# A change to a kernel

A Trainium2 kernel in raw Bass. Each change is traced through the code before it is run; then its result is given, and at the end why.

## The inputs

From the reference program:

~~~python
D_MODEL = 1024
BATCH = 1
SEQ = 256
DEPTH = 2
GRID_W = 64
CTX_LEN = 256
ATTN_HEADS = 4
ATTN_HEAD_DIM = 64
ATTN_V_DIM = 2 * ATTN_HEAD_DIM
ATTN_WIDTH = ATTN_HEADS * ATTN_V_DIM
QK_WIDTH = ATTN_HEADS * 2 * ATTN_HEAD_DIM
POOL_WINDOWS = (2, 4, 8, 16)
POOL_WIDTH = D_MODEL // 4
POOL_GROUP = POOL_WIDTH // len(POOL_WINDOWS)
CONV_WIDTH = D_MODEL // 4
CONV_KERNEL = 31
CONV_PAD = CONV_KERNEL // 2
MIX_WIDTH = ATTN_WIDTH + POOL_WIDTH + CONV_WIDTH
IN_WIDTH = 2 * QK_WIDTH + ATTN_WIDTH + POOL_WIDTH + 2 * CONV_WIDTH
SPLITS = (QK_WIDTH, 2 * QK_WIDTH, 2 * QK_WIDTH + ATTN_WIDTH,
          2 * QK_WIDTH + ATTN_WIDTH + POOL_WIDTH,
          2 * QK_WIDTH + ATTN_WIDTH + POOL_WIDTH + CONV_WIDTH)
FFN_HIDDEN = ((8 * D_MODEL + 3 * 256 - 1) // (3 * 256)) * 256
ROPE_THETA = 10000.0
EPS = 1e-6
BLOCK_Q = 128
DEPTH_2 = 1
HEAD_DIM = 64
BRANCH_WIDTH = D_MODEL // 2
N_BRANCHES = 4
Q_BLOCK = 128
FOX_HEADS = BRANCH_WIDTH // HEAD_DIM
LRU_BLOCKS = 8
LRU_C = 8.0
def setup_inputs(seed=0):
    out = dict(first_inputs(seed))
    for name, value in second_inputs(seed + 1).items():
        if name != "x":
            out[name + "_2"] = value
    return out
def setup_inputs(seed=0):
    import zlib
    import numpy as np
    out = dict(_drawn_inputs(seed))
    spreads = {}
    factors = {'norm1_g': 7.964,
     'q_norm_g': 8.0,
     'k_norm_g': 8.0,
     'lambda_q1': 5.216,
     'lambda_k1': 8.0,
     'subln_g': 64.0,
     'pool_scale': 8.0,
     'conv_dw_b': 64.0,
     'conv_ln_g': 64.0,
     'conv_ln_b': 64.0,
     'norm2_g': 6.312,
     'b_forget_2': 24.464,
     'qn_a_2': 200.0,
     'kn_a_2': 200.0,
     'conv_b_2': 200.0,
     'b_rg_a_2': 200.0,
     'b_rg_x_2': 200.0,
     'qn_c_2': 64.0,
     'kn_c_2': 64.0,
     'cmp_pos_2': 64.0,
     'ln_v_g_2': 64.0,
     'b_spatial_2': 25.584,
     'lambda_q2': 8.0,
     'lambda_k2': 8.0,
     'norm_g_2': 5.6,
     'conv_w_2': 54.784,
     'w_rg_a_2': 64.0,
     'w_rg_x_2': 64.0,
     'lru_lambda_2': 64.0,
     'cmp_k_w1_2': 8.0,
     'cmp_k_w2_2': 8.0,
     'cmp_v_w1_2': 8.0,
     'cmp_v_w2_2': 8.0}
    for name, (base, spread) in spreads.items():
        noise = np.random.default_rng([zlib.crc32(name.encode()), seed]).standard_normal(out[name].shape)
        drawn = base * np.exp(spread * noise) if base else spread * noise
        out[name] = __import__('jax').numpy.asarray(drawn.astype(out[name].dtype))
    for name, factor in factors.items():
        out[name] = (out[name] * factor).astype(out[name].dtype)
    return out
~~~

## The kernel

This version passes the check below. Parts that the changes do not touch are left out, as marked.

~~~python
import math
from contextlib import ExitStack
import numpy as np
import concourse.bass as bass
from concourse import mybir
ACT = mybir.ActivationFunctionType
ALU = mybir.AluOpType
AX = mybir.AxisListType
F32 = mybir.dt.float32
F32R = mybir.dt.float32r
P = 128
D = 1024
KC = D // P
S = 256
T = 2 * S
DEPTH = 2
HEADS = 4
DH = 64
FFN = 2816
FC = FFN // P
TAPS = 31
PAD = TAPS // 2
EPS = 1e-6
THETA = 10000.0
GRID_W = 64
WINDOWS = (2, 4, 8, 16)
UPAD = 8
LRU_C = 8.0
NH2 = 8
CMP_BLOCK, CMP_STRIDE = 32, 16
NCMP = (S - CMP_BLOCK) // CMP_STRIDE + 1
MASKED = -1e30
BLK = 8
SLOT = BLK * P
RAW = 4
SPLIT = 4
QK = 512
IN_Q, IN_K, IN_V, IN_UP, IN_A, IN_B = 0, 512, 1024, 1536, 1792, 2048
W2 = 512
Z = {}
# ... lines 41 to 46 left out
Z_WIDTH = _at
GATE_ROW = 32
def stream_order():
    def layer(l):
        a = [(f"q{c}", 8) for c in range(4)] + [(f"k{c}", 8) for c in range(4)] + [("v", 32)]
        a += [(n, 8) for n in ("up0", "up1", "cb0", "ca0", "cb1", "ca1")]
        b = [(f"wo{d}", 8) for d in range(8)]
        for j in range(FC):
            b += [(f"g{j}", 8), (f"u{j}", 8)]
        b += [(f"fo{d}", FC) for d in range(8)]
        return [(f"{n}.{l}", k) for n, k in a], [(f"{n}.{l}", k) for n, k in b]
    def mod(l, lo, hi):
        return [(f"mod{g}.{l}", 32) for g in range(lo, hi)]
    a0, b0 = layer(0)
# ... lines 61 to 68 left out
    def cols(w, c, k=KC):
        return np.ascontiguousarray(w[:, c:c + P]).reshape(k, P, P)
    def wide(w, c, n):
        return w[:, c:c + n].reshape(KC, P, n // P, P).transpose(0, 2, 1, 3).reshape(-1, P, P)
# ... lines 73 to 103 left out
        elif n in ("va", "vd"):
# ... lines 105 to 109 left out
        elif n in ("kcc", "vcc"):
            parts.append(cols(z[n], 0))
        elif n in ("ks0", "kw0"):
# ... lines 113 to 120 left out
def columns():
    at, out = 0, {}
    for n, w in (("c", 2 * KC), ("n1", 16), ("n2", 16), ("bmod", 96), ("qg", 2), ("kg", 2), ("la", 4), ("lb", 4),
                 ("sub", 2), ("ps", 4), ("cw", 4 * TAPS), ("cb", 4), ("lg", 4), ("lb2", 4),
                 ("ng2", 8), ("bf", 1), ("qna", 1), ("kna", 1), ("qnc", 1), ("knc", 1), ("w4", 16), ("b4", 4),
                 ("bra", 4), ("brx", 4), ("lam", 4), ("lnv", 4), ("pos", CMP_BLOCK)):
        out[n] = (at, w)
        at += w
    return out, at
def const_columns():
    at, out = 0, {}
    for n, w in (("ident", P), ("ones", P), ("blk", P), ("rot", P), ("cos", S), ("sin", S), ("icnt", 2 * S), ("pair", 2)):
        out[n] = (at, w)
        at += w
    first = at
    for n, w in (("cmask", 384), ("tril", P), ("cmpm", 2 * 16), ("cmp01", 2 * 16), ("ones2", S)):
        out[n] = (at, w)
        at += w
    return out, at, first
def shape_constants():
    cc, width, _ = const_columns()
    c = np.zeros((P, width), np.float32)
    def put(n, v):
        c[:, cc[n][0]:cc[n][0] + cc[n][1]] = v.reshape(P, -1)
# ... lines 145 to 153 left out
    half = DH // 2
# ... lines 155 to 159 left out
    icnt = np.zeros((P, 2, S))
    for g, w in enumerate(WINDOWS):
        n = np.clip(t + w - w // 2, 0, S) - np.clip(t - w // 2, 0, S)
        icnt[g % 2 * DH:g % 2 * DH + DH, g // 2] = 1.0 / n
# ... lines 164 to 174 left out
def parameter_columns(i):
    pc, width = columns()
    c = np.zeros((P, width), np.float32)
    def put(n, v, rows=P):
        a, w = pc[n]
        c[:rows, a:a + w] = v
    def feat(v, k):
        return np.asarray(v).reshape(-1, k, P).transpose(2, 0, 1).reshape(P, -1)
# ... lines 183 to 186 left out
    put("qg", np.tile(i["q_norm_g"], 2).T)
    put("kg", np.tile(i["k_norm_g"], 2).T)
# ... lines 189 to 198 left out
    for n, k in (("qna", "qn_a_2"), ("kna", "kn_a_2"), ("qnc", "qn_c_2"), ("knc", "kn_c_2")):
        put(n, np.tile(i[k], 2).T)
# ... lines 201 to 206 left out
    put("pos", np.tile(i["cmp_pos_2"][0].T, (2, 1)))
    return c
def block_diagonal(w):
    n = len(w) // 2
    out = np.zeros((P, n, P), np.float32)
    for g in range(2 * n):
        a = g % 2 * DH
        out[a:a + DH, g // 2, a:a + DH] = w[g]
    return out
EXTRA = {"rg_ws": (0, 2048), "bs": (2048, 512), "w1k": (2560, 4096), "w1v": (6656, 4096), "w2": (10752, 128)}
def extra_weights(i):
    def w1(w):
        return np.tile(w.reshape(CMP_BLOCK, DH, P).transpose(1, 0, 2).reshape(DH, -1), (2, 1))
    bs = np.repeat(i["b_spatial_2"][0].reshape(4, 2, P).transpose(1, 0, 2), DH, axis=0)
    return np.concatenate([
        block_diagonal(i["w_rg_a_2"][0]).reshape(P, -1), block_diagonal(i["w_rg_x_2"][0]).reshape(P, -1),
        i["w_spatial_2"][0].transpose(2, 0, 1).reshape(P, -1), bs.reshape(P, -1),
        w1(i["cmp_k_w1_2"][0]), w1(i["cmp_v_w1_2"][0]), i["cmp_k_w2_2"][0], i["cmp_v_w2_2"][0]], axis=1)
class Counts:
    def __init__(self, nc, ctx, known):
        self.nc, self.ctx, self.known = nc, ctx, known
        self.sems, self.n, self.found = {}, {}, {}
    def sem(self, name):
        if name not in self.sems:
            self.sems[name] = self.ctx.enter_context(self.nc.semaphore(name))
        return self.sems[name]
    def tick(self, name, *products, by=1):
        self.n[name] = self.n.get(name, 0) + by
        for p in products:
            assert p not in self.found, p
            self.found[p] = (name, self.n[name])
        return self.sem(name), by
    def at(self, product):
        name, n = self.known.get(product, self.found.get(product, ("unknown", 1)))
        assert not self.known or product in self.known, product
        return self.sem(name), n
def program(nc, io, known):
    pc, _ = columns()
    cc, NCONST, NFIRST = const_columns()
    NPAR = columns()[1]
    order = stream_order()
    with ExitStack() as ctx:
        counts = Counts(nc, ctx, known)
        tick, at = counts.tick, counts.at
        first, size, whole = {}, {}, {}
        b = 0
        for name, k in order:
            first[name], size[name] = b, k
            b += k
            whole[name] = b // BLK
        NSLOT = b // BLK
        groups = [name for name, _ in order]
        before = dict(zip(groups[1:], groups[:-1]))
        by_pool = set()
        for name in groups:
            n, _, l = name.partition(".")
            slots = range(first[name] // BLK, -(-(first[name] + size[name]) // BLK))
            if n[0] in "qk" and l == "0":
                by_pool.update(slots)
            elif n[:3] == "mod" or n[0] in "qk" or n[:2] == "br":
                by_pool.update(s for s in slots if s % 2)
        BASE = 16512
        state = [BASE]
        def place(name, shape, dt=F32):
            t = nc.alloc_sbuf_tensor_at(name, shape, dt, offset=state[0])
            state[0] += -(-4 * int(np.prod(shape[1:])) // 32) * 32
            return t
        XT = place("XT", [P, KC, T])
        AH_AT = state[0]
        AH = place("AH", [P, KC, T], F32R)
        AL = place("AL", [P, KC, T], F32R)
        RAWW = place("RAWW", [P, RAW, SLOT])
        WH = place("WH", [P, SPLIT, SLOT], F32R)
        WL = place("WL", [P, SPLIT, SLOT], F32R)
        CST_AT = state[0]
        CST = place("CST", [P, NFIRST])
        PAR_AT = state[0]
        PAR = place("PAR", [P, NPAR])
        PW_AT = state[0]
        PW = place("PW", [P, 2 * DEPTH, P])
        CT = place("CT", [P, KC, 2])
        C4 = place("C4", [P, KC, 4], F32R)
        MOD = place("MOD", [P, DEPTH, 48, 2])
        A1 = place("A1", [P, DEPTH, 2, KC, 2])
        SM = place("SM", [P, 256])
        SQ = place("SQ", [P, 2, T])
        RS = place("RS", [P, T])
        RR = place("RR", [P, T])
        TF = place("TF", [P, 2, T])
        REGION = state[0]
        HIDH = place("HIDH", [P, FC, T], F32R)
        HIDL = place("HIDL", [P, FC, T], F32R)
        assert state[0] <= 229376, state[0]
        END = state[0]
        state[0] = REGION
        QKN = place("QKN", [P, 8, T])
        VT = place("VT", [P, 4, 512])
        PX = place("PX", [P, 2, 2, T])
        AA = place("AA", [P, 2, T])
        AT = place("AT", [P, 2, T])
        ON = place("ON", [P, 4, 512])
        MIX = place("MIX", [P, KC, T])
        CP = place("CP", [P, 2, 2, S + 2 * PAD])
        CV = place("CV", [P, 2, T])
        UP = place("UP", [P, 2, 2, S + 2 * UPAD])
        PL = place("PL", [P, 2, T])
        QG = place("QG", [P, 2, T])
        ends = [state[0]]
        state[0] = REGION + 4 * (8 * T + 4 * 512)
        WA = place("WA", [P, 2, 2, S + 2 * UPAD])
        SGB = place("SGB", [P, 2, T])
        assert state[0] <= REGION + 4 * (8 * T + 4 * 512 + 8 * T)
        state[0] = REGION
        QN = place("QN", [P, 14, S])
        VA = place("VA", [P, 2, W2])
        VSW = place("VSW", [P, 2, 256])
        G = place("G", [P, 16, S])
        Y_AT = state[0]
        Y = place("Y", [P, 16, S])
        SG_AT = state[0]
        SG = place("SG", [P, 32, S])
        NS = place("NS", [P, 2, 384])
        CT2 = place("GT", [P, 64])
        ends.append(state[0])
        state[0] = REGION
        MH = place("MH", [P, KC, S], F32R)
        ML = place("ML", [P, KC, S], F32R)
        assert state[0] <= REGION + 4 * (14 * S + 2 * W2 + 512)
        state[0] = Y_AT
        CWV = place("CWV", [P, CMP_BLOCK, P])
        assert state[0] <= SG_AT
        state[0] = SG_AT
        CWK = place("CWK", [P, CMP_BLOCK, P])
        RGWS = place("RGWS", [P, 2048])
        XB = place("XB", [P, 4, S + 3])
        assert state[0] <= SG_AT + 4 * 32 * S
        state[0] = Y_AT - 4 * 8 * S
        KP = place("KP", [P, 2, CMP_BLOCK, 2 * NCMP])
        assert state[0] <= Y_AT
        state[0] = SG_AT
        LT = place("LT", [P, 4, S])
        MT = place("MT", [P, 2, 512])
        RG = RGWS[:, 0:1024].rearrange("p (g j e) -> p g j e", g=2, e=P)
        WS = RGWS[:, 1024:2048].rearrange("p (g t) -> p g t", t=P)
        state[0] = CST_AT + 4 * 512
        C2 = place("C2", [P, NCONST - NFIRST])
        W2KV = place("W2KV", [P, 2, DH])
        assert state[0] <= PAR_AT
        state[0] = PW_AT
        BS = place("BS", [P, 4, P])
        state[0] = AH_AT
        AHX = place("AHX", [P, KC, T])
        ALX = place("ALX", [P, KC, T])
        assert max(ends) <= 229376, (ends, END)
        B = [ctx.enter_context(nc.psum_tensor(f"bank{i}", [P, 512], F32)) for i in range(8)]
        MM, XX = (0, 1, 2, 3), (4, 5, 6, 7)
# ... lines 363 to 365 left out
        def open_bank(pe, lane, name):
            b = lane[turn[lane] % len(lane)]
            turn[lane] += 1
            if b in uses:
                pe.wait_ge(*at(("free", b, uses[b])))
            uses[b] = uses.get(b, -1) + 1
            bank_of[name] = (b, uses[b])
            counts.found[("bank", name)] = (b, uses[b])
            return B[b]
        def bank(name):
            return B[counts.found.get(("bank", name), known.get(("bank", name), (0, 0)))[0]]
        def free(name, *products):
            b, n = counts.found.get(("bank", name), known.get(("bank", name), (0, 0)))
            for p in products:
                counts.found[p] = (f"bank{b}_read", n + 1)
            counts.found[("free", b, n)] = (f"bank{b}_read", n + 1)
            return counts.sem(f"bank{b}_read"), 1
        def par(n, j=0, w=1, rows=P):
            a = pc[n][0] + j
            return PAR[0:rows, a:a + w]
        def cst(n, j=0, w=None, rows=P):
            a = cc[n][0] + j
            if a >= NFIRST:
                return C2[0:rows, a - NFIRST:a - NFIRST + (cc[n][1] - j if w is None else w)]
            return CST[0:rows, a:a + (cc[n][1] - j if w is None else w)]
        def link(eng, name, ins):
            counts.n[name] = counts.n.get(name, 0) + 1
            ins.then_inc(counts.sem(name), 1)
            eng.wait_ge(counts.sem(name), counts.n[name])
        def streams(l):
            return (0, 1) if l == 0 else (1,)
        def cols(l):
            return slice(0, T) if l == 0 else slice(S, T)
        units = {l: [(s, q, h) for s in reversed(streams(l)) for q in range(2) for h in range(HEADS)]
                 for l in range(DEPTH)}
        tiles = {l: [(s, q) for s in reversed(streams(l)) for q in range(2)] for l in range(DEPTH)}
        filler = {0: [(0, g) for g in range(4, 12)] + [(1, g) for g in range(4)], 1: [(1, g) for g in range(4, 12)]}
        def half(pool, l, j, hf, w, win, st):
            r = slice(hf * DH, hf * DH + DH)
            o = UPAD - w // 2
            dst = PL[r, j, :].rearrange("p (s t) -> p s t", s=2)[:, st, :]
            n = st.stop - st.start
            ic = cst("icnt", j * S, S)[r, :].unsqueeze(1).to_broadcast([DH, n, S])
            link(pool, "pool_chain", pool.tensor_tensor(dst, win[:, :, o:o + S], ic, ALU.mult))
            ins = pool.tensor_tensor(dst, dst, UP[r, j, st, UPAD:UPAD + S], ALU.subtract)
            key = ("pl", l, j) if hf else ("pl_half", l, j)
            ins.then_inc(*tick("pool_means", key))
            pool.wait_ge(*at(key))
        def hidden_upper(act, l, j, cs):
            act.wait_ge(*at(("hf", l, j)))
            act.activation(HIDH[:, j, cs], TF[:, j % 2, cs], ACT.Identity).then_inc(*tick("operand_upper", ("hidh", l, j)))
        def hidden_left(l, j, cs):
            dve = nc.vector
            dve.wait_ge(*at(("hidh", l, j)))
            dve.tensor_tensor(HIDL[:, j, cs], TF[:, j % 2, cs], HIDH[:, j, cs].bitcast(F32), ALU.subtract) \
                .then_inc(*tick("hidden_ready", (("hid", l), j)))
        XS = slice(S, T)
        RUNS = [f"qa{c}" for c in range(4)] + [f"ka{c}" for c in range(4)] + [f"qc{c}" for c in range(4)] + ["ks0", "kw0"]
        GAINS = ["qna"] * 4 + ["kna"] * 4 + ["qnc"] * 4 + ["knc"] * 2
        UNITS = 24
# ... lines 426 to 428 left out
        FG = RS[:, S:T]
        H1 = RR[:, S:S + 64].rearrange("p (w g c) -> p w g c", w=2, g=2)
        KCN = RR[:, S + 64:S + 80]
        VC = RR[0:NCMP, S + 80:S + 80 + P]
        PC = TF[:, :, 0:256].rearrange("p q (h c) -> p q h c", c=32)
        XC, RA = XT[:, 0:4, 0:S], XT[:, 4:8, 0:S]
        IG, UD = AHX[:, 0:4, 0:S], AHX[:, 4:8, 0:S]
        E2, VD = ALX[:, 0:4, 0:S], ALX[:, 4:8, 0:S]
        CROW, NROW = AHX[:, 0:4, 0:S], AHX[:, 4:8, 0:S]
        ACC = ALX[:, 0:4, 0:S]
        VBD = XT[:, 0:2, 0:S]
        PCT = XT[:, 2:4, 0:S]
        FT = NS[0:8].rearrange("p a b -> p (a b)")
        FL, FC_, FN = FT[:, 0:S], FT[:, S:2 * S], FT[:, 2 * S:3 * S]
        def pp(i, q):
            return XT[:, 4 + 2 * (i % 2) + q, 0:(q + 1) * P]
        GT = CT2
        MTF = TF
        def head_rows(i):
            b, h = divmod(i, 8)
            if b == 0:
                r = slice(h % 2 * DH, h % 2 * DH + DH)
                return QN[r, h // 2, :], QN[r, 4 + h // 2, :]
            r = slice(h // 4 * DH, h // 4 * DH + DH)
            return QN[r, 8 + h % 4, :], QN[r, 11 + b, :]
        def second_pe(pe, by_feature, by_token, sum_squares, transposes, product):
            sum_squares("n3", cst("ones"), KC, XS)
            def operand(name, fill="h3"):
                by_feature(name, fill, XS, S)
# ... lines 458 to 558 left out
            def turned(i):
                ps = open_bank(pe, XX, ("pT2", i))
                pe.wait_ge(*at(("p2", i, 1)))
                transposes(ps, [pp(i, 0), pp(i, 1)[:, 0:P], pp(i, 1)[:, P:2 * P]], ("pT2", i))
            def values(i):
                b, h = divmod(i, 8)
                ps = open_bank(pe, XX, ("o2", i))
                pe.wait_ge(*at(("pTs", i)))
                pt = SQ[:, i % 2, :]
                v = [VA[:, t, h * DH:(h + 1) * DH] if b == 0 else VSW[:, t, (b - 1) * P + h // 4 * DH:(b - 1) * P + h // 4 * DH + DH]
                     for t in range(2)]
                pe.matmul(ps[:, 0:DH], pt[:, 0:P], v[0], start=True, stop=True)
                pe.matmul(ps[:, DH:2 * DH], pt[:, P:2 * P], v[0], start=True, stop=False)
                pe.matmul(ps[:, DH:2 * DH], pt[:, 2 * P:3 * P], v[1], start=False, stop=True) \
                    .then_inc(*tick("values_done", ("o2", i)))
# ... lines 574 to 601 left out
        def second_act(act, square, root):
# ... lines 603 to 606 left out
            for n, dst, key in (("rg_ws", RGWS[:], "rgws"), ("bs", BS[:].rearrange("p a b -> p (a b)"), "bs"),
# ... lines 608 to 610 left out
                a, w = EXTRA[n]
                act.dma_start(dst, io["extra"][:, a:a + w]).then_inc(*tick(f"{key}_landed", key, by=16))
            act.dma_start(C2[:], io["cst"][:, NFIRST:NCONST]).then_inc(*tick("c2_landed", "c2", by=16))
            root("n3", RS, S, 1.0 / D)
            def head_evac(c):
                act.wait_ge(*at(("mm", RUNS[c], 0)))
                square(bank(RUNS[c])[:, 0:S], slice(0, S))
                g = SM[:, 128:129] if c < 4 else SM[:, 129:130] if 8 <= c < 12 else par(GAINS[c])
                act.activation(QN[:, c, :], bank(RUNS[c])[:, 0:S], ACT.Identity, scale=g).then_inc(*free(RUNS[c], ("qn_raw", c)))
            def head_root(c):
                act.wait_ge(*at(("rr_2", c - 1) if c else "rr3"))
                root(("qk2", c), RS, S, 1.0 / DH)
# ... lines 623 to 700 left out
            for h in range(8):
                for src, dst in ((FC_[h:h + 1, :], CROW), (FN[h:h + 1, :], NROW)):
                    act.dma_start(dst[h % 2 * DH:h % 2 * DH + 1, h // 2, :], src) \
                        .then_inc(*tick("rows_landed", *(["rows_landed"] if h == 7 and dst is NROW else []), by=16))
            for c in (14, 15):
                gate(act, c)
# ... lines 707 to 745 left out
        def gate(act, c):
            act.wait_ge(*at(("mm", f"G{c}", 0)))
            act.activation(G[:, c, :], bank(f"G{c}")[:, 0:S], ACT.Silu).then_inc(*free(f"G{c}", ("G", c)))
        def second_dve(dve, weights, L, reciprocal_root):
# ... lines 750 to 764 left out
            def head(c):
                reciprocal_root(("qk2", c), S, ("rr_2", c))
                dve.wait_ge(*at(("qn_raw", c)))
                dve.tensor_tensor(QN[:, c, :], QN[:, c, :], RR[:, 0:S], ALU.mult).then_inc(*tick("heads_ready", ("qn", c)))
                dve.wait_ge(*at(("qn", c)))
# ... lines 770 to 920 left out
            def bc(ap, n):
                return ap.unsqueeze(2).to_broadcast([P, ap.shape[1], n])
# ... lines 923 to 971 left out
            def output(i):
# ... lines 973 to 986 left out
                else:
# ... lines 988 to 990 left out
                    a = ACC[:, h // 4:h // 4 + 3:2, h % 4 * DH:(h % 4 + 1) * DH]
                    dve.tensor_tensor(a, a, t, ALU.add).then_inc(*tick("nsa_sums", ("nsa", i)))
                    dve.wait_ge(*at(("nsa", i)))
            def gated(b):
                for q in range(2):
                    dve.wait_ge(*at(("yT", b, q)))
                    dve.tensor_tensor(Y[:, 4 * b:4 * b + 4, q * P:(q + 1) * P], bank(("yT", b, q))[:].rearrange("p (a b) -> p a b", b=P),
                                      G[:, 4 * b:4 * b + 4, q * P:(q + 1) * P], ALU.mult) \
                        .then_inc(*free(("yT", b, q), *([("y_full", b)] if q else [("yg", b)])))
# ... lines 1000 to 1016 left out
            for d in range(8):
                for n in range(4):
# ... lines 1019 to 1025 left out
                    dst = TF[:, d % 2, 0:S] if n == 0 else RR[:, 0:S]
                    dve.tensor_tensor(dst, bank(name)[:, 0:S], SG[:, 8 * n + d, :], ALU.mult).then_inc(*free(name, ("bp", d, n)))
                    dve.wait_ge(*at(("bp", d, n)))
                    if n:
# ... lines 1030 to 1038 left out
            for d in range(8):
                if d:
                    weights(f"wo{d}.2")
                dve.wait_ge(*at(("mm", f"wo{d}.2", 0)))
                dve.tensor_tensor(XT[:, d, XS], XT[:, d, XS], bank(f"wo{d}.2")[:, 0:S], ALU.add).then_inc(*free(f"wo{d}.2", ("out", d)))
        def merged_left(dve, d):
            dve.wait_ge(*at(("mh", d)))
            dve.tensor_tensor(ML[:, d, :], TF[:, d % 2, 0:S], MH[:, d, :].bitcast(F32), ALU.subtract) \
                .then_inc(*tick("merged_ready", ("merged", d)))
        block = ctx.enter_context(nc.Block())
        @block.tensor
        def _(pe):
            squares = [0]
            def product(name, banks, acts, rhs_of, n, wide=False):
                b0, k = first[name], size[name]
                per = n // P if wide else 1
                for kb in range(k // per):
# ... lines 1056 to 1058 left out
                    if b % BLK == 0 or kb == 0:
                        pe.wait_ge(*at(("lo", i)))
                    o = b % BLK * P
                    w = [x[:, i % SPLIT, o:o + (n if wide else P)] for x in (WH, WL)]
# ... lines 1063 to 1078 left out
            def by_feature(name, fill, cs, n, src=None):
                ps = open_bank(pe, MM, name)[:, 0:n]
                hi, lo = src or (AH, AL)
                def acts(kb):
                    pe.wait_ge(*at((fill, kb)))
                product(name, [ps], acts, lambda kb, t: (hi[:, kb, cs], lo[:, kb, cs]), n)
            def by_token(name, fill, tile_cols, n):
                banks = [open_bank(pe, MM, (name, t))[:, 0:n] for t in range(len(tile_cols))]
                def acts(kb):
                    pe.wait_ge(*at((fill, kb)))
                product(name, banks, acts, lambda kb, t: (AH[:, kb, tile_cols[t]:tile_cols[t] + P],
                                                          AL[:, kb, tile_cols[t]:tile_cols[t] + P]), n, wide=True)
            def sum_squares(name, lhs, n_terms, cs):
                ps = open_bank(pe, XX, name)
                n = cs.stop - cs.start
                for k in range(n_terms):
                    q = squares[0]
                    pe.wait_ge(*at(("sq", q)))
                    pe.matmul(ps[:, 0:n], lhs, SQ[:, q % 2, cs], start=(k == 0), stop=(k == n_terms - 1)) \
                        .then_inc(*tick("squares_used", ("sq_used", q), *([("sum", name)] if k == n_terms - 1 else [])))
                    squares[0] += 1
            def modulation(l, g):
# ... lines 1101 to 1103 left out
                for kb in range(KC):
                    slot = first[name] // BLK + kb // 2
                    if kb % 2 == 0:
                        pe.wait_ge(*at(("lo", slot)))
                    o = kb % 2 * 512
                    for j, x in enumerate((WH, WL)):
# ... lines 1110 to 1113 left out
            def modulation_turned(l, g):
                ps = open_bank(pe, XX, ("modT", l, g))
                pe.wait_ge(*at(("mod_rows", l, g)))
                for j in range(4):
                    mm = pe.matmul(ps[:, 2 * j:2 * j + 2], TF[0:4, g % 2, j * P:(j + 1) * P], cst("pair", 0, 2, 4),
                                   start=True, stop=True)
                mm.then_inc(*tick("modulation_done", ("modT", l, g)))
            def transposes(ps, pieces, *keys):
                for j, piece in enumerate(pieces):
                    n = piece.shape[0]
                    mm = pe.transpose(ps[0:piece.shape[1], j * P:j * P + n], piece, cst("ident", 0, n, n))
                mm.then_inc(*tick("transposes_done", *keys))
# ... lines 1126 to 1139 left out
            for l in range(DEPTH):
# ... lines 1141 to 1143 left out
                def head_stats(c, l=l):
                    qc = cs if c < 4 else slice(0, T)
                    sum_squares(("qk", l, c), cst("blk"), 1, qc)
                    ps = open_bank(pe, XX, ("rot", l, c))
                    pe.wait_ge(*at(("qg", l, c)))
                    pe.matmul(ps[:, 0:S], cst("rot"), QG[:, c % 2, S:T], start=True, stop=True) \
                        .then_inc(*tick("rotated", ("rot", l, c)))
                for c in range(8):
                    qc = cs if c < 4 else slice(0, T)
                    by_feature(f"{'qk'[c // 4]}{c % 4}.{l}", ("h1", l), qc, qc.stop - qc.start)
                    if c:
                        head_stats(c - 1)
# ... lines 1156 to 1160 left out
                def scores(i, l=l):
                    s, q, h = us[i]
                    nk = T if s else S
                    if i == 0:
                        for c in range(8):
                            pe.wait_ge(*at(("qkn", l, c)))
                    for c in range(2):
                        ps = open_bank(pe, MM, ("s", l, i, c))
                        r = slice(c * DH, c * DH + DH)
                        q0 = s * S + q * P
                        pe.matmul(ps[:, 0:nk], QKN[r, h, q0:q0 + P], QKN[r, 4 + h, 0:nk], start=True, stop=True) \
                            .then_inc(*tick("scores_done", ("s", l, i, c)))
                def turn_probs(i, l=l):
                    nk = T if us[i][0] else S
                    ps = open_bank(pe, XX, ("aT", l, i))
                    pe.wait_ge(*at(("a", l, i)))
                    transposes(ps, [AA[:, i % 2, j * P:(j + 1) * P] for j in range(nk // P)], ("aT", l, i))
                def values(i, l=l):
                    s, q, h = us[i]
                    nk = T if s else S
                    ps = open_bank(pe, XX, ("o", l, i))
                    if i == 0:
                        for t in range(4):
                            pe.wait_ge(*at(("vt", l, t)))
                    pe.wait_ge(*at(("aTs", l, i)))
                    for j in range(nk // P):
                        mm = pe.matmul(ps[:, 0:P], AT[:, i % 2, j * P:(j + 1) * P],
                                       VT[:, j, h * P:(h + 1) * P], start=(j == 0), stop=(j == nk // P - 1))
                    mm.then_inc(*tick("values_done", ("o", l, i)))
                pe.wait_ge(*at("pw"))
                for i in range(len(us) + 2):
                    if i < len(us):
                        scores(i)
                    if i < len(filler[l]):
                        modulation(*filler[l][i])
                    if 1 <= i <= len(filler[l]):
                        modulation_turned(*filler[l][i - 1])
                    if 1 <= i <= len(us):
                        turn_probs(i - 1)
                    if i >= 2:
                        values(i - 2)
                ncs = T if l == 0 else S
                for j in range(2):
                    ps = open_bank(pe, XX, ("pool", l, j))
                    pe.wait_ge(*at(("pl", l, j)))
                    pe.matmul(ps[:, 0:ncs], PW[:, 2 * l + j, :], PL[:, j, cs], start=True, stop=True) \
                        .then_inc(*tick("pooled", ("pool", l, j)))
                ps = open_bank(pe, XX, ("cmean", l))
                for j in range(2):
# ... lines 1210 to 1227 left out
        def _(sp):
            for s in range(NSLOT):
                if s >= RAW:
                    p = s - RAW
                    sp.wait_ge(*at(("lo", p)))
                sp.dma_start(RAWW[:, s % RAW, :], io["w"][s]).then_inc(*tick(f"landed{s % RAW}", ("landed", s), by=16))
            for kc in range(KC):
                sp.wait_ge(*at(("out", kc)))
            sp.dma_start(io["out"], XT[:, :, S:T]).then_inc(*tick("stored", "stored", by=16))
            sp.wait_ge(*at("stored"))
        @block.gpsimd
        def _(pool):
            done = [0]
            def upper_parts(until):
                while done[0] < until:
                    i = done[0]
                    pool.wait_ge(*at(("landed", i)))
                    if i >= SPLIT:
                        pool.wait_ge(*at(("slot", i - SPLIT)))
                    pool.tensor_scalar(WH[:, i % SPLIT, :], RAWW[:, i % RAW, :], 1.0, 0.0, ALU.mult, ALU.add) \
                        .then_inc(*tick("upper", ("hi", i)))
                    if i in by_pool:
                        pool.wait_ge(*at(("hi", i)))
                        pool.tensor_tensor(WL[:, i % SPLIT, :], RAWW[:, i % RAW, :], WH[:, i % SPLIT, :].bitcast(F32), ALU.subtract) \
                            .then_inc(*tick("pool_lower", ("lo", i)))
                    done[0] += 1
            for l in range(DEPTH):
                upper_parts(whole[f"ca1.{l}"])
                st = slice(0, 2) if l == 0 else slice(1, 2)
                L = S + 2 * UPAD
                for j in range(2):
                    pool.wait_ge(*at(("up", l, j)))
                    cur, w = UP[:, j, st, :], 1
                    for k in range(2 if j == 0 else 4):
                        ln = L - 2 * w + 1
                        rows = slice(0, P)
                        if (j, k) in ((0, 1), (1, 3)):
                            rows = slice(DH, P)
                        dst = WA[rows, k % 2, st, 0:ln]
                        link(pool, "pool_chain", pool.tensor_tensor(dst, cur[rows, :, 0:ln], cur[rows, :, w:w + ln], ALU.add))
                        cur = WA[:, k % 2, st, :]
                        w *= 2
                        if (j, k) in ((0, 0), (1, 2)):
                            g = 2 * j
                            half(pool, l, j, 0, WINDOWS[g], WA[0:DH, k % 2, st, :], st)
                    half(pool, l, j, 1, WINDOWS[2 * j + 1], WA[DH:P, (1 if j == 0 else 3) % 2, st, :], st)
            upper_parts(whole["vd"])
            pool.wait_ge(*at("rgws"))
            pool.wait_ge(*at("c2"))
            tril = cst("tril").unsqueeze(1).to_broadcast([P, 8, P])
            pool.tensor_tensor(WS, WS, tril, ALU.mult).then_inc(*tick("ws_masked", "ws_masked"))
            pool.wait_ge(*at("ws_masked"))
            upper_parts(NSLOT)
        @block.scalar
        def _(act):
            squares = [0]
            act.dma_start(PAR[:], io["par"]).then_inc(*tick("par_landed", "params", by=16))
            act.dma_start(CST[:], io["cst"][:, 0:NFIRST]).then_inc(*tick("cst_landed", "consts", by=16))
            act.dma_start(XT[:], io["x"]).then_inc(*tick("x_landed", "x_in", by=16))
            act.dma_start(PW[:].rearrange("p a b -> p (a b)"), io["pw"]).then_inc(*tick("pw_landed", "pw", by=16))
            def square(src, cs, **kw):
                q = squares[0]
                if q >= 2:
                    act.wait_ge(*at(("sq_used", q - 2)))
                squares[0] += 1
                return act.activation(SQ[:, q % 2, cs], src, ACT.Square, **kw).then_inc(*tick("squares_ready", ("sq", q)))
            def root(name, dst, n, mean, free_it=True):
                act.wait_ge(*at(("sum", name)))
                act.activation(dst[:, 0:n], bank(name)[:, 0:n], ACT.Sqrt, bias=SM[:, 8:9], scale=mean) \
                    .then_inc(*free(name, ("root", name)))
            def norm_squares(l, w, cs):
                for kc in range(KC):
                    for s in ((0, 1) if cs.start == 0 else (1,)):
                        if (w, l) == ("n1", 0):
                            act.wait_ge(*at("x_in"))
                        else:
                            act.wait_ge(*at(("x", "wo", l, kc, s) if w == "n2" else ("x", "fo", l - 1, kc, s)))
                    square(XT[:, kc, cs], cs)
            def norm_upper(l, w, which, cs, prev):
                act.wait_ge(*at(prev))
                for kc in range(KC):
                    for s in ((0, 1) if cs.start == 0 else (1,)):
                        sl = slice(s * S, s * S + S)
                        act.wait_ge(*at(("hn", w, l, kc, s)))
                        act.activation(AH[:, kc, sl], TF[:, kc % 2, sl], ACT.Identity,
                                       bias=MOD[:, l, 24 * which + kc, s:s + 1]) \
                            .then_inc(*tick("operand_upper", ("ah", w, l, kc, s)))
# ... lines 1315 to 1323 left out
            def modulation_rows(l, g):
                act.wait_ge(*at(("mm", f"mod{g}.{l}", 0)))
                if len(turned_rows) >= 2:
                    act.wait_ge(*at(("modT",) + turned_rows[-2]))
                turned_rows.append((l, g))
                act.activation(TF[0:4, g % 2, :], bank(f"mod{g}.{l}")[0:4, :], ACT.Copy) \
                    .then_inc(*free(f"mod{g}.{l}", ("mod_rows", l, g)))
            modulation_rows(0, 0)
            modulation_rows(0, 1)
# ... lines 1333 to 1336 left out
            for l in range(DEPTH):
# ... lines 1338 to 1343 left out
                def head_evac(c):
                    qc = cs if c < 4 else slice(0, T)
                    n = qc.stop - qc.start
                    name = f"{'qk'[c // 4]}{c % 4}.{l}"
                    act.wait_ge(*at(("mm", name, 0)))
                    square(bank(name)[:, 0:n], qc)
# ... lines 1350 to 1352 left out
                    g = SM[:, 12 + l:13 + l] if c < 4 else par("kg", l)
                    if l == 1 and c == 0:
                        act.wait_ge(*at(("mm", "fo7.0", 0)))
                    act.activation(QG[:, c % 2, qc], bank(name)[:, 0:n], ACT.Identity, scale=g) \
                        .then_inc(*free(name, ("qg", l, c)))
                def head_root(c):
                    n = n_x if c < 4 else T
                    if c:
                        act.wait_ge(*at(("rr", l, c - 1)))
                    root(("qk", l, c), RS, n, 1.0 / DH)
                for c in range(8):
                    head_evac(c)
                    if c:
                        head_root(c - 1)
                for t in range(4):
                    act.wait_ge(*at(("mm", f"v.{l}", t)))
                    act.activation(VT[:, t, :], bank((f"v.{l}", t))[:], ACT.Copy).then_inc(*free((f"v.{l}", t), ("vt", l, t)))
                head_root(7)
                st = slice(0, 2) if l == 0 else slice(1, 2)
                for j in range(2):
                    act.wait_ge(*at(("mm", f"up{j}.{l}", 0)))
                    if j == 0:
                        act.wait_ge(*at(("zeros", l)))
                    act.activation(UP[:, j, st, UPAD:UPAD + S], bank(f"up{j}.{l}")[:, 0:n_x].rearrange("p (s t) -> p s t", t=S), ACT.Copy) \
                        .then_inc(*free(f"up{j}.{l}", ("up", l, j)))
                for j in range(2):
                    act.wait_ge(*at(("mm", f"cb{j}.{l}", 0)))
                    act.activation(SGB[:, j, cs], bank(f"cb{j}.{l}")[:, 0:n_x], ACT.Sigmoid) \
                        .then_inc(*free(f"cb{j}.{l}", ("sgb", l, j)))
                us = units[l]
                def probs(i):
                    nk = T if us[i][0] else S
                    if i == 0:
                        act.wait_ge(*at(("cp", l, 1)))
                        act.wait_ge(*at(("pl", l, 1)))
                    for c in range(2):
                        act.wait_ge(*at(("nmax", l, i, c)))
                        if i >= 2:
                            act.wait_ge(*at(("a", l, i - 2)))
                        act.activation(PX[:, i % 2, c, 0:nk], bank(("s", l, i, c))[:, 0:nk], ACT.Exp,
                                       bias=SM[:, 16 + 2 * (i % 4) + c:17 + 2 * (i % 4) + c],
                                       accum_out=SM[:, 32 + 2 * i + c:33 + 2 * i + c]) \
                            .then_inc(*free(("s", l, i, c), ("p", l, i, c)))
                def turned(i):
                    nk = T if us[i][0] else S
                    act.wait_ge(*at(("aT", l, i)))
                    if i >= 2:
                        act.wait_ge(*at(("o", l, i - 2)))
                    act.activation(AT[:, i % 2, 0:nk], bank(("aT", l, i))[:, 0:nk], ACT.Copy) \
                        .then_inc(*free(("aT", l, i), ("aTs", l, i)))
                def output(i):
                    s, q, h = us[i]
                    act.wait_ge(*at(("o", l, i)))
                    act.wait_ge(*at(("ratio", l, i)))
                    o = ON[:, 2 * s + q, h * P:(h + 1) * P]
                    act.activation(o, bank(("o", l, i))[:, 0:P], ACT.Identity, scale=SM[:, 64 + i:65 + i]) \
                        .then_inc(*free(("o", l, i), ("orow", l, i)))
                    act.wait_ge(*at(("orow", l, i)))
                    act.activation(RS[:, 0:P], o, ACT.Square, accum_out=SM[:, 80 + i:81 + i]) \
                        .then_inc(*tick("output_squares", ("oss", l, i)))
                for i in range(len(us) + 2):
                    if i < len(us):
                        probs(i)
                    if i < len(filler[l]):
                        modulation_rows(*filler[l][i])
                    if 1 <= i <= len(us):
                        turned(i - 1)
                    if i >= 2:
                        output(i - 2)
                act.wait_ge(*at(("oss", l, len(us) - 1)))
                act.activation(SM[:, 96:96 + len(us)], SM[:, 80:80 + len(us)], ACT.Sqrt, bias=SM[:, 8:9], scale=1.0 / P) \
                    .then_inc(*tick("output_roots", ("oroot", l)))
                for j in range(2):
                    act.wait_ge(*at(("pool", l, j)))
                    act.activation(MIX[:, 4 + j, cs], bank(("pool", l, j))[:, 0:n_x], ACT.Identity, scale=par("ps", 2 * l + j)) \
                        .then_inc(*free(("pool", l, j), ("mix", l, 4 + j)))
                for j in range(2):
                    act.wait_ge(*at(("cd", l, j)))
# ... lines 1431 to 1463 left out
        def _(dve):
            done = [0]
            def lower_parts(until):
                while done[0] < until:
                    i = done[0]
                    done[0] += 1
                    if i in by_pool:
                        continue
                    dve.wait_ge(*at(("hi", i)))
                    dve.tensor_tensor(WL[:, i % SPLIT, :], RAWW[:, i % RAW, :], WH[:, i % SPLIT, :].bitcast(F32), ALU.subtract) \
                        .then_inc(*tick("lower", ("lo", i)))
            def weights(name):
                prev = before.get(name)
                got = max(whole[prev] if prev else 0, whole[name] - 1)
                until = min(got + SPLIT, NSLOT)
                lower_parts(until)
            def L(ins):
                link(dve, "dve_chain", ins)
            for t in (CP, UP):
                L(dve.memset(t[:], 0.0))
            L(dve.memset(SM[:, 8:9], EPS))
# ... lines 1485 to 1502 left out
            def modulation(l, g):
                dve.wait_ge(*at(("modT", l, g)))
                o = 4 * g
                bias = par("bmod", 48 * l + o, 4).unsqueeze(2).to_broadcast([P, 4, 2])
                dve.tensor_tensor(MOD[:, l, o:o + 4, :], bank(("modT", l, g))[:, 0:8].rearrange("p (a b) -> p a b", b=2),
                                  bias, ALU.add).then_inc(*free(("modT", l, g), ("mod", l, g)))
                dve.wait_ge(*at(("mod", l, g)))
                for w, n, oc in ((0, "n1", 8), (1, "n2", 32)):
                    if oc <= o < oc + 8:
                        gain = par(n, 8 * l + o - oc, 4).unsqueeze(2).to_broadcast([P, 4, 2])
                        L(dve.scalar_tensor_tensor(out=A1[:, l, w, o - oc:o - oc + 4, :], in0=MOD[:, l, o:o + 4, :], scalar=1.0,
                                                   in1=gain, op0=ALU.add, op1=ALU.mult))
            def reciprocal_root(name, n, *keys):
                dve.wait_ge(*at(("root", name)))
                dve.reciprocal(RR[:, 0:n], RS[:, 0:n]).then_inc(*tick("reciprocals", *keys))
                dve.wait_ge(*at(keys[0]))
# ... lines 1519 to 1531 left out
            def left(l, w, which, cs, fill, kc):
                ss = (0, 1) if cs.start == 0 else (1,)
                for s in ss:
                    sl = slice(s * S, s * S + S)
                    dve.wait_ge(*at(("ah", w, l, kc, s)))
                    ins = dve.scalar_tensor_tensor(out=AL[:, kc, sl], in0=TF[:, kc % 2, sl],
                                                   scalar=MOD[:, l, 24 * which + kc, s:s + 1],
                                                   in1=AH[:, kc, sl].bitcast(F32), op0=ALU.add, op1=ALU.subtract)
                    ins.then_inc(*tick("operand_ready", ("al", w, l, kc, s), *([(fill, kc)] if s == 1 else [])))
# ... lines 1541 to 1562 left out
            for l in range(DEPTH):
# ... lines 1564 to 1593 left out
                if l == 1:
                    L(dve.memset(CP[:], 0.0))
                    dve.memset(UP[:], 0.0).then_inc(*tick("zeroed", ("zeros", l)))
                else:
                    dve.memset(SM[:, 9:10], 0.0).then_inc(*tick("zeroed", ("zeros", l)))
                st = slice(0, 2) if l == 0 else slice(1, 2)
                for j in range(2):
# ... lines 1601 to 1604 left out
                    dve.tensor_tensor(CP[:, j, st, PAD:PAD + S], bank(f"ca{j}.{l}")[:, 0:n_x].rearrange("p (s t) -> p s t", t=S),
                                      SGB[:, j, cs].rearrange("p (s t) -> p s t", t=S), ALU.mult) \
                        .then_inc(*free(f"ca{j}.{l}", ("cp", l, j)))
                us = units[l]
                taps = [(j, k) for j in range(2) for k in range(TAPS)]
                per = -(-len(taps) // len(us))
                def tap(j, k):
# ... lines 1612 to 1614 left out
                    if k == 0:
                        dve.wait_ge(*at(("cp", l, j)))
                        ins = dve.tensor_scalar(dst, src, w, par("cb", 2 * l + j), ALU.mult, ALU.add)
                    else:
# ... lines 1619 to 1623 left out
                def maxima(i):
                    nk = T if us[i][0] else S
                    for c in range(2):
                        dve.wait_ge(*at(("s", l, i, c)))
                        if i >= 4:
                            dve.wait_ge(*at(("p", l, i - 4, c)))
                        o = 16 + 2 * (i % 4) + c
                        dve.tensor_reduce(SM[:, o:o + 1], bank(("s", l, i, c))[:, 0:nk], AX.X, ALU.max, negate=True) \
                            .then_inc(*tick("maxima", ("nmax", l, i, c)))
# ... lines 1633 to 1647 left out
                def some_taps(n):
                    for _ in range(min(n, len(taps))):
                        tap(*taps.pop(0))
# ... lines 1651 to 1702 left out
def arrays(i):
    xt = np.concatenate([i["ctx"][0], i["x"][0]], axis=0).T.reshape(KC, P, T).transpose(1, 0, 2)
    return {
        "x": np.ascontiguousarray(xt),
        "w": weight_stream(i["w_mod"], i["w_in"], i["w_out"], i["w_ffn_in"], i["w_ffn_out"], i["w_in_2"],
                           i["w_branch_2"], i["w_out_2"]),
        "par": parameter_columns(i),
        "cst": shape_constants(),
        "pw": np.concatenate([block_diagonal(i["pool_w"][l]) for l in range(DEPTH)], axis=1).reshape(P, -1),
        "extra": extra_weights(i),
    }
def launchable(bacc, laid_out, known):
    nc = bacc.Bacc("TRN2", target_bir_lowering=False, num_devices=1)
    io = {n: nc.dram_tensor(f"in_{n}_dram", v.shape, F32, kind="ExternalInput").ap() for n, v in laid_out.items()}
    io["out"] = nc.dram_tensor("out_dram", (P, KC, S), F32, kind="ExternalOutput").ap()
    return nc, program(nc, io, known)
def kernel(**inputs):
    import concourse.bacc as bacc
    from concourse.bass_utils import run_bass_kernel_spmd
    laid_out = arrays({k: np.asarray(v) for k, v in inputs.items()})
    _, known = launchable(bacc, laid_out, {})
    nc, _ = launchable(bacc, laid_out, known)
    r = run_bass_kernel_spmd(nc, [{f"in_{n}_dram": v for n, v in laid_out.items()}], core_ids=[0])
    return r.results[0]["out_dram"].transpose(2, 1, 0).reshape(1, S, D)
~~~

## The check

Each version is built for the chip and then run in the instruction-level simulator with its race detector on. The run must end, and the outputs must be finite and agree with the reference within bounds. A version can fail by a data race, a semaphore race, a deadlock, NaN or inf, wrong values, a read of memory that it has not written, or a refusal by the build. The simulator fills memory that was never written with NaN and refuses most reads of bytes that still belong to an earlier tile.

## Change 1, to the kernel above

~~~diff
--- before.py
+++ after.py
@@ -263,7 +263,9 @@
             slots = range(first[name] // BLK, -(-(first[name] + size[name]) // BLK))
             if n[0] in "qk" and l == "0":
                 by_pool.update(slots)
-            elif n[:3] == "mod" or n[0] in "qk" or n[:2] == "br":
+            elif n[:3] == "mod" and name in groups[4:]:
+                by_pool.update(s for s in slots if s % 4 == 1)
+            elif n[0] in "qk" or n[:2] == "br":
                 by_pool.update(s for s in slots if s % 2)
         BASE = 16512
         state = [BASE]
@@ -305,6 +307,7 @@
         AA = place("AA", [P, 2, T])
         AT = place("AT", [P, 2, T])
         ON = place("ON", [P, 4, 512])
+        MIX_AT = state[0]
         MIX = place("MIX", [P, KC, T])
         CP = place("CP", [P, 2, 2, S + 2 * PAD])
         CV = place("CV", [P, 2, T])
@@ -312,10 +315,11 @@
         PL = place("PL", [P, 2, T])
         QG = place("QG", [P, 2, T])
         ends = [state[0]]
-        state[0] = REGION + 4 * (8 * T + 4 * 512)
+        state[0] = MIX_AT
         WA = place("WA", [P, 2, 2, S + 2 * UPAD])
+        assert state[0] <= MIX_AT + 4 * 4 * T
+        state[0] = MIX_AT + 4 * 6 * T
         SGB = place("SGB", [P, 2, T])
-        assert state[0] <= REGION + 4 * (8 * T + 4 * 512 + 8 * T)
         state[0] = REGION
         QN = place("QN", [P, 14, S])
         VA = place("VA", [P, 2, W2])
@@ -1251,26 +1255,28 @@
                         pool.tensor_tensor(WL[:, i % SPLIT, :], RAWW[:, i % RAW, :], WH[:, i % SPLIT, :].bitcast(F32), ALU.subtract) \
                             .then_inc(*tick("pool_lower", ("lo", i)))
                     done[0] += 1
+            def window(l, j, k, st):
+                w = 2 ** k
+                ln = S + 2 * UPAD - 2 * w + 1
+                if k == 0:
+                    pool.wait_ge(*at(("up", l, j)))
+                rows = slice(DH, P) if (j, k) in ((0, 1), (1, 3)) else slice(0, P)
+                cur = UP[:, j, st, :] if k == 0 else WA[:, (k - 1) % 2, st, :]
+                link(pool, "pool_chain", pool.tensor_tensor(WA[rows, k % 2, st, 0:ln], cur[rows, :, 0:ln], cur[rows, :, w:w + ln],
+                                                            ALU.add))
+                if (j, k) in ((0, 0), (1, 2)):
+                    half(pool, l, j, 0, 2 * w, WA[0:DH, k % 2, st, :], st)
+                elif rows.start:
+                    half(pool, l, j, 1, 2 * w, WA[DH:P, k % 2, st, :], st)
             for l in range(DEPTH):
                 upper_parts(whole[f"ca1.{l}"])
                 st = slice(0, 2) if l == 0 else slice(1, 2)
-                L = S + 2 * UPAD
-                for j in range(2):
-                    pool.wait_ge(*at(("up", l, j)))
-                    cur, w = UP[:, j, st, :], 1
-                    for k in range(2 if j == 0 else 4):
-                        ln = L - 2 * w + 1
-                        rows = slice(0, P)
-                        if (j, k) in ((0, 1), (1, 3)):
-                            rows = slice(DH, P)
-                        dst = WA[rows, k % 2, st, 0:ln]
-                        link(pool, "pool_chain", pool.tensor_tensor(dst, cur[rows, :, 0:ln], cur[rows, :, w:w + ln], ALU.add))
-                        cur = WA[:, k % 2, st, :]
-                        w *= 2
-                        if (j, k) in ((0, 0), (1, 2)):
-                            g = 2 * j
-                            half(pool, l, j, 0, WINDOWS[g], WA[0:DH, k % 2, st, :], st)
-                    half(pool, l, j, 1, WINDOWS[2 * j + 1], WA[DH:P, (1 if j == 0 else 3) % 2, st, :], st)
+                steps = [(0, 0), (0, 1), (1, 0), (1, 1), (1, 2), (1, 3)]
+                for i, (ml, g) in enumerate(filler[l]):
+                    upper_parts(whole[f"mod{g}.{ml}"])
+                    if i < len(steps):
+                        pool.wait_ge(*at(("hi", done[0] - 1)))
+                        window(l, *steps[i], st)
             upper_parts(whole["vd"])
             pool.wait_ge(*at("rgws"))
             pool.wait_ge(*at("c2"))
@@ -1382,9 +1388,6 @@
                 us = units[l]
                 def probs(i):
                     nk = T if us[i][0] else S
-                    if i == 0:
-                        act.wait_ge(*at(("cp", l, 1)))
-                        act.wait_ge(*at(("pl", l, 1)))
                     for c in range(2):
                         act.wait_ge(*at(("nmax", l, i, c)))
                         if i >= 2:
~~~

### Trace

1. The hunks.
- H1: `by_pool` takes `mod` slots with `s % 4 == 1`, only for groups in `groups[4:]`; touches `pool_lower`, `lower`, `("lo", i)`, `WL`.
- H2: `MIX_AT` records the start of `MIX`.
- H3: `WA` moves onto `MIX` chunk 0 onward, `SGB` onto `MIX` chunks 6–7; both leave `PX`/`AA`.
- H4: the window loop becomes `window(l, j, k, st)`, interleaved with `upper_parts(whole["mod…"])`, with a new wait on `("hi", done[0] - 1)`; touches `WA`, `UP`, `PL`, `pool_chain`, `pool_means`, `upper`.
- H5: `probs(0)` loses its waits on `("cp", l, 1)` and `("pl", l, 1)`.

2. H1. Does each slot keep exactly one producer of `("lo", i)`? GpSimd writes `WL` `if i in by_pool`, and `lower_parts` runs `continue` on the same set. A `mod` group outside `groups[4:]` falls to `n[0] in "qk"` (false for "m") and `"br"` (false), so VectorE takes all four slots. Both producers first wait on `("hi", i)`, which follows `("slot", i - SPLIT)`, so `WL` reuse is ordered either way. VectorE reaches its slots through `weights`; the calls inside the attention loop are left out (lines 1651–1702), and slots with even `s` already depended on them.

3. H3, bytes. One `MIX` chunk is 4·512 = 2048 B. `WA` is 2·2·272·4 = 4352 B, under the asserted 8192, so it covers chunks 0, 1 and 256 B of chunk 2. `SGB` sits at `MIX_AT` + 12288 and is 4096 B long, ending at 16384, the end of `MIX`; `CP` starts there untouched. `ends` is taken before these placements, so the total does not grow.

4. H5, what the removed waits guarded. The old `WA` began at `REGION` + 24576, the start of `PX` (8192 B), and `SGB` followed at +4352 up to +8448, into `AA`. `("pl", l, 1)` kept the `PX` write behind the last `WA` read; `("cp", l, 1)` kept it behind the last `SGB` read. After H3, `PX` and `AA` share no bytes with either. Did the waits order anything else? `TF` writes in `modulation_rows` carry their own `modT` waits; `AT` follows `("aT", l, i)`. The readers of `PL` and `CP` keep theirs: `pe.wait_ge(*at(("pl", l, j)))` and `dve.wait_ge(*at(("cp", l, j)))` in `tap`.

5. `SGB` on chunks 6–7. ScalarE writes `SGB[:, j, cs]`, VectorE reads it for `CP` and ticks `("cp", l, j)`. Can the `MIX` write of chunks 6–7 overtake that read? The writer is left out (lines 1431–1463). The printed ScalarE code before it waits on `("cd", l, j)`, and the convolution begins with `tap(j, 0)` waiting on `("cp", l, j)`. Chunks 4–5 from `("pool", l, j)` lie at 8192–12288, between `WA` and `SGB`, and overlap neither.

6. First writes over older data. In layer 1 these bytes held `HIDH`/`HIDL` of layer 0, last read by `fo7.0`. ScalarE waits on `("mm", "fo7.0", 0)` in `head_evac` at `l == 1 and c == 0`, before it issues the `SGB` and `UP` writes. `window` at `k == 0` waits on `("up", l, j)`, so the first `WA` write follows that too. Layer 0's `MIX` readers come before layer 0's FFN. Every `WA` read has a write under the name `WA` first, as step 7 shows.

7. H4, arithmetic, with L = 272.
- (0,0): w = 1, ln = 271, all rows, slot 0; `half` with window 2, rows 0–63, o = 7, reads 7..262.
- (0,1): w = 2, ln = 269, rows 64–127, reads slot 0 up to 270, writes slot 1; `rows.start` = 64 gives `half` with window 4, o = 6.
- (1,0), (1,1): ln 271 and 269, all rows; `rows.start` = 0, no `half`.
- (1,2): w = 4, ln = 265, reads slot 1 up to 268, writes slot 0; window 8, o = 4.
- (1,3): w = 8, ln = 257, reads slot 0 up to 264, writes slot 1; window 16, o = 0, reads 0..255.
Windows 2, 4, 8, 16 equal `WINDOWS`; slots, rows and lengths equal the old loop's. `filler` has 12 and 8 entries, so all six steps run in both layers. Each sum is closed by `link`, and each `half` by `pool.wait_ge(*at(key))`, which matters because the Trainium skill, GPSIMD Engine Reference, warns that consecutive Pool instructions are no barrier between cores. The new wait on `("hi", done[0] - 1)` is on a semaphore only GpSimd increments, for a product already ticked; its value is unambiguous.

8. H4, cycles. `upper_parts(whole["mod…"])` for filler i waits on `("slot", s - SPLIT)`. For filler 0 those are the four slots before it, used by TensorE before the attention loop. For filler i they belong to filler i−1, consumed by `modulation` on trip i−1, which needs only slots GpSimd has already passed. `window(l, 0, 0)` needs `("up", l, 0)` and `window(l, 1, 0)` needs `("up", l, 1)`; ScalarE issues both before `probs(0)`, from matmuls that need slots below `whole["ca1.l"]`. `("pl", l, j)` is awaited by TensorE only after the loop. No cycle forms in the printed lines. After layer 0, `upper_parts(whole["ca1.1"])` carries on; after layer 1, `whole["vd"]`.

9. `WA` against the writers of `MIX` chunks 0–2. These chunks come from attention output; the writer is left out. Is it behind the last `WA` read in `window(l, 1, 3)` on trip 5? GpSimd finishes that step, waiting on `("pl", l, 1)`, before `upper_parts` for filler 6 ticks `("hi", …)`. The `("lo", …)` for filler 6 follows, and TensorE waits on it in `modulation(*filler[l][6])` on trip 6. In layer 0 there are 16 units and the loop runs to trip 17; in layer 1 there are 8 units, and `values(7)` is on trip 9. Both last `values` matmuls are issued after that wait. `("oroot", l)` follows `("oss", l, len(us) - 1)`, which follows the last `("o", l, i)`. The row scale for `ON` comes from `("oroot", l)`, so a `MIX` write built from normalised `ON` is ordered after `("pl", l, 1)`. TensorE also waits on `("pl", l, 1)` directly before the pool matmul.

10. Other GpSimd neighbours. `window` now runs beside VectorE attention work. The Trainium skill, SBUF — State Buffer, states that the shared port pair only blocks the later instruction until the first ends, a delay rather than a fault. All `window` operands are fp32 SBUF with equal start partitions.

11. Weighing. The arithmetic is unchanged, the removed waits guarded aliases that are gone, and no wait cycle appears. The riskiest new access is `WA` over `MIX` chunks 0–2; it is closed by `pool.wait_ge(*at(key))` for `("pl", l, 1)` followed by `pe.wait_ge(*at(("lo", slot)))` for filler 6. The residual risk lies in the unprinted `MIX` writers and VectorE's `weights` calls. The version should pass.

Verdict before the run: it passes the check (chance of passing: 77 in 100).

### Result

The version failed with a data race.

~~~text
RaceCondition: Serialization hazard (Pool instruction with Q7 core 4 reading SBUF partitions 64-79 then Pool instruction with Q7 core 0 reading SBUF partitions 64-79): the earlier instruction is Pool instruction #60 and engine Pool is only synchronized with Pool instructions through #59 when the current instruction issues; two Q7 cores both reading, or both writing, the same 16 SBUF partitions at the same time can corrupt data and hang the Pool engine (seen on trn2 hardware). Make the Pool engine wait for the earlier instruction's completion before it issues the current one.
Earlier instruction:
I-12622 :  PL TensorTensor wait:S[upper]>=42 out=[dt.float32r@WL_54_set+1024:[[4096, 128], [1, 1024]]] in=[dt.float32@RAWW_52_set+1024:[[4096, 128], [1, 1024]], dt.float32@WH_53_set+1024:[[4096, 128], [1, 1024]]] op=AluOpType.subtract  update:S[pool_lower]++1
Current instruction:
I-12624 :  PL TensorTensor wait:S[upper]>=42 out=[dt.float32@WA_81_set+70176:[[1088, 64], [272, 2], [1, 269]]] in=[dt.float32@WA_81_set+69632:[[1088, 64], [272, 2], [1, 269]], dt.float32@WA_81_set+69634:[[1088, 64], [272, 2], [1, 269]]] op=AluOpType.add  update:S[pool_chain]++1
~~~

## Trying a fix

The message sets the `WL` subtract I-12622, Pool instruction #60, against the `window` sum I-12624; Pool is synchronised only through #59. `upper` at 42 means slot 41, and 41 % 4 == 1 puts it in `by_pool`. GpSimd therefore ends that slot with a subtract ticking `pool_lower`, but the line added in H4 waits for `("hi", done[0] - 1)`, the `WH` copy before it. The sum starts at partition 64, so core 0 serves 64-79 while core 4 may still serve them for the subtract. The repair must wait for the last instruction `upper_parts` issued: `("lo", …)` where the slot is in `by_pool`, `("hi", …)` otherwise. Mending the wait before `window` covers all six steps in both layers; `link` and `half` already close the rest.

~~~diff
--- before.py
+++ after.py
@@ -1276,5 +1276,6 @@
                     upper_parts(whole[f"mod{g}.{ml}"])
                     if i < len(steps):
-                        pool.wait_ge(*at(("hi", done[0] - 1)))
+                        last = done[0] - 1
+                        pool.wait_ge(*at(("lo" if last in by_pool else "hi", last)))
                         window(l, *steps[i], st)
             upper_parts(whole["vd"])
~~~

The count of `pool_lower` now includes #60, so the subtract has completed before any sum at partition 64 is issued. The semaphore is raised only by GpSimd's own earlier instructions, so the wait adds no cycle, and no space changes. The choice by `by_pool` avoids waiting on VectorE's `lower`. What remains is a second fault hidden behind this one, most likely where `WA` or `SGB` meets an unprinted `MIX` access; the ordering found in the trace makes that less likely. Chance of passing: 84 in 100.

The patched version passed the check.

The run confirms that a wait on the subtract's own completion removes the race; the other hunks passed only together with it, and the patched version was not run on a chip. The patch cures the fault and adds no order elsewhere: it gives up only the overlap of the last subtract with the next sum, and every hunk of the change stays. Only steps (0,1) and (1,3) start at partition 64; the other four sums start at partition 0 like the subtract, so for them this rule does not need the wait. The printed code shows no other seam to mend.

## Why change 1 failed

In the original kernel an all-row sum followed `upper_parts`, and its `link` wait closed it before the 64-row sum.

On trn2 such a meeting has been seen to corrupt data and hang the engine; whether the cores meet depends on timing.

The trace in hindsight. Step 7 said of the new wait that "its value is unambiguous". It tested for a semaphore race and did not ask whether `("hi", done[0] - 1)` marks the last Pool instruction. It even quoted the warning that consecutive Pool instructions are no barrier, but applied it only inside `window`.

Slot counts would have shown the case: if four `mod` groups (16 slots) come first, q, k, v and six more (8 + 4 + 6) bring the count to 34. So `mod5.0` likely ends at slot 41, which `s % 4 == 1` selects. Step (1,3) also starts at partition 64 and likely had the same fault.

Step 10, headed "Other GpSimd neighbours", looked at VectorE instead of the preceding Pool instruction, and compared start partitions only within one instruction.

Step 6 is slightly off: `MIX` spans `REGION` + 49152 to 65536, past the 45056 B of `HIDH`, so it overlays `HIDL` only.

Step 11 ranked the `WA` alias riskiest and placed the residual risk in unprinted lines, while the faulty seam is in printed GpSimd code. The patched version leaves that alias alone and passes.

To carry over. Where a GpSimd instruction starts at a different partition from one issued before it, so that different Q7 cores can serve the same 16 partitions, find on every branch the last such instruction before it. Check that some wait or explicit drain between the two covers that instruction's completion; a wait on a later Pool instruction's completion also serves, as in the original kernel.
